# A change to a kernel

A Trainium2 kernel in raw Bass for eight cores. Each change is traced through the code before it is run; then its result is given, and at the end why.

## The inputs

From the reference program:

~~~python
D_MODEL = 1024
BATCH = 8
SEQ = 2048
DEPTH = 1
DEC_BATCH = 128
DEC_SEQ = 8
D_MIX = D_MODEL
D_A = D_MIX // 2
D_B = D_MIX - D_A
HEAD_A = 128
H_A = D_A // HEAD_A
DK = HEAD_A
DV = HEAD_A
HEAD_B = 128
H_B = D_B // HEAD_B
CHUNK_A = 64
CHUNK_B = 128
D_IN = 4 * D_A + 3 * D_B
EPS = 1e-6
def setup_inputs(seed: int = 0) -> dict:
    key = jax.random.key(seed)
    ks = jax.random.split(key, 14)
    f32 = jnp.float32
    x_prompt = jax.random.normal(ks[0], (BATCH, SEQ, D_MODEL), f32)
    x_sample = jax.random.normal(ks[1], (DEC_BATCH, DEC_SEQ, D_MODEL), f32)
    state_hgrn = 0.3 * jax.random.normal(ks[2], (DEPTH, DEC_BATCH, H_A, DK, DV), f32)
    norm_g = 1.0 + 0.02 * jax.random.normal(ks[3], (DEPTH, D_MODEL), f32)
    w_in = jax.random.normal(ks[4], (DEPTH, D_MODEL, D_IN), f32) * D_MODEL ** -0.5
    lb_logits = 0.5 * jax.random.normal(ks[5], (DEPTH + 1, D_A), f32)
    hgrn_norm_g = 1.0 + 0.02 * jax.random.normal(ks[6], (DEPTH, D_A), f32)
    sgu_ln_g = 1.0 + 0.02 * jax.random.normal(ks[7], (DEPTH, D_B), f32)
    sgu_ln_b = 0.02 * jax.random.normal(ks[8], (DEPTH, D_B), f32)
    w_s = jax.random.normal(ks[9], (DEPTH, H_B, CHUNK_B, CHUNK_B), f32) * CHUNK_B ** -0.5
    b_s = 1.0 + 0.1 * jax.random.normal(ks[10], (DEPTH, H_B, CHUNK_B), f32)
    w_out = jax.random.normal(ks[11], (DEPTH, D_MIX, D_MODEL), f32) * D_MIX ** -0.5
    final_norm_g = 1.0 + 0.02 * jax.random.normal(ks[12], (D_MODEL,), f32)
    return {"x_prompt": x_prompt, "x_sample": x_sample, "state_hgrn": state_hgrn,
            "norm_g": norm_g, "w_in": w_in, "lb_logits": lb_logits,
            "hgrn_norm_g": hgrn_norm_g, "sgu_ln_g": sgu_ln_g, "sgu_ln_b": sgu_ln_b,
            "w_s": w_s, "b_s": b_s, "w_out": w_out, "final_norm_g": final_norm_g}
~~~

## The kernel

This version passes the check below. Parts that the changes do not touch are left out, as marked.

~~~python
import numpy as np
import ml_dtypes
from contextlib import ExitStack
import concourse.bass as bass
import concourse.mybir as mybir
from concourse.bass_utils import run_bass_kernel_spmd
F32 = mybir.dt.float32
BF16 = mybir.dt.bfloat16
U8 = mybir.dt.uint8
AF = mybir.ActivationFunctionType
ALU = mybir.AluOpType
EPS = 1e-6
# ... lines 13 to 16 left out
D = 1024
DIN = 3584
# ... lines 19 to 23 left out
SI = 2
# ... lines 25 to 27 left out
class Waits:
# ... lines 29 to 31 left out
    def wait_ge(self, sem, value):
        if value > self.met.get(sem, 0):
            self.met[sem] = value
            self.e.wait_ge(sem, value)
def hs(h):
    return slice(128 * h, 128 * h + 128)
def f2(a):
    return a.rearrange("p h t -> p (h t)")
# ... lines 40 to 43 left out
def build_nc():
    nc = bass.Bass("TRN2", target_bir_lowering=False)
    def din(name, shape, dt=F32):
        return nc.dram_tensor(name, list(shape), dt, kind="ExternalInput").ap()
    def dout(name, shape, dt=F32):
        return nc.dram_tensor(name, list(shape), dt, kind="ExternalOutput").ap()
# ... lines 50 to 75 stand in the diff
    ss_o = dout("ss_o", [16, 4, 128, 128])
    vp_o = dout("vp_o", [128, 512])
    vs_o = dout("vs_o", [128, 512])
    def x_rows(i):
        n = TILE_N[i]
        return xs if i == SI else xp[128 * n:128 * n + 128, :]
    def y_rows(i):
        n = TILE_N[i]
        return ys if i == SI else yp[128 * n:128 * n + 128, :]
    with ExitStack() as es:
        def sb(name, shape, dt=F32):
            return es.enter_context(nc.sbuf_tensor(name, list(shape), dt))
        def sbn(n, name, shape, dt=F32):
            return [sb("%s%d" % (name, k), shape, dt) for k in range(n)]
        def sem(name):
            return es.enter_context(nc.semaphore(name))
        banks = [es.enter_context(nc.psum_tensor("bank%d" % k, [128, 512], F32)) for k in range(8)]
        w_in_sb = sb("w_in_sb", [128, 8, DIN], BF16)
        w_out_sb = sb("w_out_sb", [128, 8, D], BF16)
        xin = sbn(2, "xin", [128, D])
# ... lines 96 to 98 left out
        Tt = sb("Tt", [128, 4, 256])
        kk = sb("kk", [128, 4, 256], BF16)
        bb = sb("bb", [128, 4, 256])
# ... lines 102 to 115 left out
        gv = sbn(2, "gv", [128, 512])
# ... lines 117 to 119 left out
        mhalf = sb("mhalf", [128, 4])
        sTm = sbn(3, "sTm", [128, 512], BF16)
# ... lines 122 to 130 left out
        res = sbn(2, "res", [128, D])
        ssx = sbn(2, "ssx", [128, 1])
        rsx = sbn(2, "rsx", [128, 1])
        ssf = sbn(2, "ssf", [128, 1])
# ... lines 135 to 152 stand in the diff
        ones1 = sb("ones1", [1, 128])
        WcTb = sb("WcTb", [128, 512], BF16)
        WbdTb = sb("WbdTb", [128, 512], BF16)
        C_P = sb("C_P", [128, 512])
        C_S = sb("C_S", [128, 512])
        s0buf = sbn(3, "s0buf", [128, 512])
        s0b = sbn(2, "s0b", [128, 512], BF16)
        KhTm = sbn(2, "KhTm", [128, 512], BF16)
# ... lines 161 to 172 stand in the diff
               s0buf[0][:], s0buf[1][:], s0buf[2][:],
               f32view(Qt[1], "p h t -> p (h t)"), f32view(Kt[1], "p h t -> p (h t)"), f32view(Kh[1], "p h t -> p (h t)"),
               f32view(sza[1], "p h t -> p (h t)"), f32view(gu[1], "p h t -> p (h t)"), f32view(szb[1], "p h t -> p (h t)"),
# ... lines 176 to 190 stand in the diff
        a_F, a_Q, a_ZA, a_ZB, a_U, a_V, v_I = (sem(n) for n in ("a_F", "a_Q", "a_ZA", "a_ZB", "a_U", "a_V", "v_I"))
        v_kk, a_ln, v_scan, v_rcol, a_ercol, v_E, a_dcol, a_en, a_ep, v_dcS, g_Q, g_K, g_Kh = (sem(n) for n in (
            "v_kk", "a_ln", "v_scan", "v_rcol", "a_ercol", "v_E", "a_dcol", "a_en", "a_ep", "v_dcS", "g_Q", "g_K", "g_Kh"))
        v_bn, g_vpow, v_vrs, a_vhat, a_vout, v_vout = (sem(n) for n in ("v_bn", "g_vpow", "v_vrs", "a_vhat", "a_vout", "v_vout"))
        t_sc, v_sTm, t_kT, v_KhT, v_Spb, t_o, t_u, v_S = (sem(n) for n in ("t_sc", "v_sTm", "t_kT", "v_KhT", "v_Spb", "t_o", "t_u", "v_S"))
        a_osq, v_rso, g_rso, v_on, t_m, v_t1, g_Pm, g_mixB = (sem(n) for n in ("a_osq", "v_rso", "g_rso", "v_on", "t_m", "v_t1", "g_Pm", "g_mixB"))
        t_onT, v_mixA, t_out, v_res, a_fsq, v_rsf, g_rsf, a_fsc, g_y = (sem(n) for n in (
            "t_onT", "v_mixA", "t_out", "v_res", "a_fsq", "v_rsf", "g_rsf", "a_fsc", "g_y"))
        a_s0b, v_KhTm, t_q, t_uq, v_snew, a_oT, t_oT = (sem(n) for n in ("a_s0b", "v_KhTm", "t_q", "t_uq", "v_snew", "a_oT", "t_oT"))
# ... lines 200 to 204 left out
        def tensor(e):
            w = Waits(e)
            freed = {}
            turn = [0]
            def take(bank):
                if bank in freed:
                    w.wait_ge(*freed[bank])
            def proj_bank(key):
                bk = turn[0] % 3
                turn[0] += 1
                bank_of[key] = bk
# ... lines 216 to 245 stand in the diff
                    mm = e.transpose(pb[:, hs(c)], xn[:, hs(c)], idb[:])
                mm.then_inc(t_xT, 1)
                freed[bk] = (v_hT, i + 1)
            def feat(g, r, bp, full, read):
                n = tok(r)
                bk = proj_bank((g, r, bp))
# ... lines 252 to 256 left out
                for bl in range(2):
                    col = 512 * g + 128 * (2 * bp + bl)
                    for c in range(8):
                        mm = e.matmul(banks[bk][:, bl * n:(bl + 1) * n], w_in_sb[:, c, col:col + 128], hT[r % 2][:, c, 0:n],
                                      start=(c == 0), stop=(c == 7))
                mm.then_inc(full, 1)
                freed[bk] = (read, 2 * r + bp + 1)
            def rows(g, i, full, read):
                r, j = ROUND_OF[i]
                bk = proj_bank((g, i))
# ... lines 267 to 270 left out
                for c in range(8):
                    mm = e.matmul(banks[bk][:], hT[r % 2][:, c, 128 * j:128 * j + 128], w_in_sb[:, c, 512 * g:512 * g + 512],
# ... lines 273 to 275 left out
            def scores(i):
# ... lines 277 to 281 left out
                for h in range(4):
                    e.matmul(banks[3][0:64, hs(h)], Kv[:, h, t0:t0 + 64], Qv[:, h, t0:t0 + 128], start=True, stop=True)
                    mm = e.matmul(banks[3][64:128, 128 * h + 64:128 * h + 128], Kv[:, h, t0 + 64:t0 + 128],
# ... lines 285 to 291 left out
                for h in range(4):
                    mm = e.transpose(pb[:, hs(h)], Khv[:, h, t0:t0 + 128], idb[:])
                mm.then_inc(t_kT, 1)
                freed[5] = (v_KhT, i + 1)
            def o_u(i):
# ... lines 297 to 303 left out
                for h in range(4):
                    e.matmul(banks[ob][:, hs(h)], Qv[:, h, 128 * j:128 * j + 128], Spb[i % 2][:, hs(h)], start=True, stop=False)
                    mm = e.matmul(banks[ob][:, hs(h)], sTm[i % 2][:, hs(h)], Vt[i % 4][:, hs(h)], start=False, stop=True)
                mm.then_inc(t_o, 1)
# ... lines 308 to 310 left out
                for h in range(4):
                    mm = e.matmul(banks[5][:, hs(h)], KhT[i % 2][:, hs(h)], Vt[i % 4][:, hs(h)], start=True, stop=True)
                mm.then_inc(t_u, 1)
                freed[5] = (v_S, oset(i))
            def o_sample():
                take(4)
                w.wait_ge(v_sTm, SI + 1)
                w.wait_ge(v_I, SI + 1)
                for h in range(4):
                    e.matmul(banks[4][:, hs(h)], Vt[SI][:, hs(h)], sTm[2][:, hs(h)], start=(h == 0), stop=False, skip_group_check=True)
            def state_q(q):
                Qv = fm(Qt[SR], 128)
                w.wait_ge(a_s0b, q + 1)
                for h in range(4):
                    mm = e.matmul(banks[4][:, 128 * h + 8 * q:128 * h + 8 * q + 8], s0b[q % 2][:, hs(h)], Qv[:, h, 8 * q:8 * q + 8],
                                  start=False, stop=(q == 15 and h == 3), skip_group_check=True)
                mm.then_inc(t_q, 1)
                bk = 5 if q % 2 == 0 else 3
                take(bk)
                w.wait_ge(v_KhTm, q + 1)
                for h in range(4):
                    mm = e.matmul(banks[bk][:, hs(h)], KhTm[q % 2][:, hs(h)], Vt[SI][:, hs(h)], start=True, stop=True)
                mm.then_inc(t_uq, 1)
# ... lines 334 to 339 stand in the diff
                freed[4] = (v_on, SI + 1)
            def mix(i):
                Wb = WbdTb if i == SI else WcTb
                take(3)
                w.wait_ge(a_vhat, i + 1)
                for h in range(4):
                    mm = e.matmul(banks[3][:, hs(h)], vhat[i % 4][:, hs(h)], Wb[:, hs(h)], start=True, stop=True)
                mm.then_inc(t_m, 1)
                freed[3] = (v_t1, i + 1)
            def onT(i):
# ... lines 350 to 352 left out
                for h in range(4):
                    mm = e.transpose(pb[:, hs(h)], on[i % 2][:, hs(h)], idb[:])
                mm.then_inc(t_onT, 1)
                freed[7] = (v_mixA, i + 1)
            def out(i, hf):
                bk = 7 if hf == 0 else 3
# ... lines 359 to 363 left out
                for c in range(8):
                    mm = e.matmul(banks[bk][:], mixT[i % 2][:, c, :], w_out_sb[:, c, 512 * hf:512 * hf + 512], start=(c == 0), stop=(c == 7))
                mm.then_inc(t_out, 1)
                freed[bk] = (v_res, 2 * i + hf + 1)
            def F(r, bp):
                feat(G_F, r, bp, t_F, a_F)
            def Q(r, bp):
                feat(G_Q, r, bp, t_Q, a_Q)
            def ZA(r, bp):
                feat(G_ZA, r, bp, t_ZA, a_ZA)
            def ZB(r, bp):
                feat(G_ZB, r, bp, t_ZB, a_ZB)
            def U(r, bp):
                feat(G_U, r, bp, t_U, a_U)
            def V(i):
# ... lines 379 to 387 stand in the diff
            F(2, 0), onT(1), F(2, 1), scores(2), Q(2, 0), out(1, 0), Q(2, 1), o_sample(), state_q(0), ZA(2, 0), out(1, 1), xT(5)
            ZA(2, 1), state_q(1), ZB(2, 0), ZB(2, 1), state_q(2), U(2, 0), U(2, 1), state_q(3), xT(6), V(3)
# ... lines 390 to 412 left out
        def scalar(e):
            w = Waits(e)
            def cast(gi):
                for c in range(0, 8, 2):
                    k = 8 * gi + c
# ... lines 418 to 424 stand in the diff
                        e.activation(w_out_sb[:, c, 512 * hf:512 * hf + 512], wst[k % NSLOT], AF.Copy).then_inc(a_cast, 1)
            def xsq(i):
                w.wait_ge(d_xin[i % 2], 16 * (i // 2 + 1))
                w.wait_ge(t_xT, i)
                e.activation(xn[:], xin[i % 2][:], AF.Square, accum_out=ssx[i % 2][:]).then_inc(a_xsq, 1)
            def src(key, n):
                return banks[bank_of[key]][:, 0:2 * n]
            def F(r, bp):
                w.wait_ge(t_F, 2 * r + bp + 1)
                w.wait_ge(v_scan, r)
                e.activation(half(Tt, tok(r), bp), src((G_F, r, bp), tok(r)), AF.Tanh, scale=0.5).then_inc(a_F, 1)
            def ln(r):
                Tv = fm(Tt, tok(r))
                w.wait_ge(v_kk, r + 1)
                for h in range(4):
                    op = e.activation(Tv[:, h, :], Tv[:, h, :], AF.Ln, scale=lncol[:, h, 0:1], bias=lncol[:, h, 1:2])
                op.then_inc(a_ln, 1)
            def Q(r, bp):
                w.wait_ge(t_Q, 2 * r + bp + 1)
                w.wait_ge(g_Q, r)
                e.activation(half(qs, tok(r), bp), src((G_Q, r, bp), tok(r)), AF.Silu).then_inc(a_Q, 1)
            def ZA(r, bp):
                w.wait_ge(t_ZA, 2 * r + bp + 1)
                w.wait_ge(v_cast, NCAST if r == 1 else 0)
                if r >= 2:
                    w.wait_ge(v_mixA, TILES[r - 2][-1] + 1)
                e.activation(half(sza[r % 2], tok(r), bp), src((G_ZA, r, bp), tok(r)), AF.Silu).then_inc(a_ZA, 1)
            def ZB(r, bp):
                w.wait_ge(t_ZB, 2 * r + bp + 1)
                if r >= 2:
                    w.wait_ge(g_Pm, TILES[r - 2][-1] + 1)
                e.activation(half(szb[r % 2], tok(r), bp), src((G_ZB, r, bp), tok(r)), AF.Silu).then_inc(a_ZB, 1)
# ... lines 457 to 475 left out
            def U(r, bp):
                w.wait_ge(t_U, 2 * r + bp + 1)
                e.activation(half(gu[r % 2], tok(r), bp), src((G_U, r, bp), tok(r)), AF.Gelu_apprx_tanh).then_inc(a_U, 1)
# ... lines 479 to 483 left out
            def vh(i):
# ... lines 485 to 487 left out
                e.activation(vhat[i % 4][:], gv[i % 2][:], AF.Identity, scale=vrs[i % 2][:, 0:1], bias=vrs[i % 2][:, 1:2]).then_inc(a_vhat, 1)
                if i in (SI, NT_ALL - 1):
                    w.wait_ge(a_vhat, i + 1)
                    e.activation(gv[i % 2][:], gv[i % 2][:], AF.Identity, scale=vrs[i % 2][:, 0:1], bias=vrs[i % 2][:, 1:2]).then_inc(a_vout, 1)
# ... lines 492 to 502 left out
            def s0c(q):
# ... lines 504 to 506 left out
                e.activation(s0b[q % 2][:], s0buf[q % 3][:], AF.Copy).then_inc(a_s0b, 1)
            def oT():
                w.wait_ge(t_q, 16)
                w.wait_ge(d_so[1], 16 * 5)
                e.activation(oT_sb[:], banks[4][:], AF.Copy).then_inc(a_oT, 1)
            def fsq(i):
                w.wait_ge(v_res, 2 * i + 2)
                w.wait_ge(t_out, 2 * i + 2)
                e.activation(mixT[i % 2][:].rearrange("p c t -> p (c t)"), res[i % 2][:], AF.Square, accum_out=ssf[i % 2][:]).then_inc(a_fsq, 1)
# ... lines 516 to 529 stand in the diff
            U(1, 0), U(1, 1), gvv(2), vh(2), osq(1), fsq(0), fsc(0)
            F(2, 0), F(2, 1), xsq(5), ln(2), Q(2, 0), Q(2, 1), s0c(0), ZA(2, 0), ZA(2, 1), s0c(1), ZB(2, 0), fsq(1), xsq(6), ZB(2, 1), s0c(2)
            exps(2), U(2, 0), fsc(1), U(2, 1), s0c(3), gvv(3)
# ... lines 533 to 541 left out
            for r in range(3, NR):
# ... lines 543 to 545 left out
                F(r, 0), F(r, 1)
                if r + 1 < NR:
                    xsq(TILES[r + 1][0])
                ln(r), Q(r, 0), Q(r, 1), ZA(r, 0), ZA(r, 1), ZB(r, 0)
                if r + 1 < NR:
                    xsq(TILES[r + 1][1])
                ZB(r, 1), exps(r), U(r, 0), U(r, 1), osq(a), gvv(c), fsq(z), vh(c), gvv(d), fsc(z), vh(d), osq(b), fsq(a), fsc(a)
            z, (a, b) = TILES[NR - 2][-1], TILES[NR - 1]
# ... lines 554 to 561 stand in the diff
                e.tensor_scalar(lncol[:, :, 2], lncol[:, :, 1], 0.25, -0.25, ALU.mult, ALU.add).then_inc(v_lb, 1)
# ... lines 563 to 579 stand in the diff
                    w.wait_ge(d_w[k % NSLOT], 16 * (k // NSLOT + 1))
                    if gi < 7:
                        g = W_ORDER[gi]
                        e.tensor_scalar(w_in_sb[:, c, 512 * g:512 * g + 512], wst[k % NSLOT], ngc[:, c:c + 1], None, ALU.mult).then_inc(v_cast, 1)
                    else:
                        hf = gi - 7
                        e.tensor_copy(w_out_sb[:, c, 512 * hf:512 * hf + 512], wst[k % NSLOT]).then_inc(v_cast, 1)
            def xT(i):
                r, j = ROUND_OF[i]
                w.wait_ge(t_xT, i + 1)
                pb = banks[bank_of[("xT", i)]][:].bitcast(BF16)
                e.tensor_copy(hT[r % 2][:, :, 128 * j:128 * j + 128], pb.rearrange("p (c t) -> p c t", c=8)).then_inc(v_hT, 1)
            def kks(r):
                Tv, kv = fm(Tt, tok(r)), fm(kk, tok(r))
                w.wait_ge(a_F, 2 * r + 2)
                w.wait_ge(g_K, r)
                w.wait_ge(v_lb, 5)
                for h in range(4):
                    op = e.tensor_scalar(kv[:, h, :], Tv[:, h, :], lncol[:, h, 2:3], lncol[:, h, 3:4], ALU.mult, ALU.add)
                op.then_inc(v_kk, 1)
# ... lines 600 to 607 stand in the diff
                    e.tensor_copy(rcol[:], bb4[:, :, :, 63]).then_inc(v_rcol, 1)
# ... lines 609 to 615 stand in the diff
                w.wait_ge(v_rcol, k)
                w.wait_ge(g_Kh, r)
                bb4 = bb[:].rearrange("p h (j t) -> p h j t", j=2)
                E4 = E1[:].rearrange("p h (j t) -> p h j t", j=2)
                e.tensor_tensor(E4, bb4, rcol[:].unsqueeze(3).to_broadcast([128, 4, 2, 128]), ALU.subtract).then_inc(v_E, 1)
# ... lines 621 to 624 left out
            def bn(i):
                w.wait_ge(a_V, i + 1)
                e.bn_stats(stat[i % 2][:], gv[i % 2][:]).then_inc(v_bn, 1)
# ... lines 628 to 634 left out
                e.tensor_scalar(vrs[i % 2][:, 0:1], mv[i % 2][:, 1:2], EPS, None, ALU.add).then_inc(v_bn, 1)
            def vr(i):
                w.wait_ge(g_vpow, i + 1)
                e.scalar_tensor_tensor(vrs[i % 2][:, 1:2], mv[i % 2][:, 0:1], -1.0, vrs[i % 2][:, 0:1], ALU.mult, ALU.mult).then_inc(v_vrs, 1)
            def vout(i):
                k = 1 if i == SI else 2
                w.wait_ge(a_vout, k)
                e.tensor_tensor(gv[i % 2][:], gv[i % 2][:], g_bc[:], ALU.mult).then_inc(v_vout, 1)
                w.wait_ge(v_vout, 2 * k - 1)
                e.tensor_tensor(gv[i % 2][:], gv[i % 2][:], b_bc[:], ALU.add).then_inc(v_vout, 1)
            def I(i):
                w.wait_ge(t_I, i + 1)
                if i >= 4 and i - 4 != SI:
                    w.wait_ge(t_u, oset(i - 4))
                if i - 4 == SI:
                    w.wait_ge(t_uq, 16)
# ... lines 651 to 660 stand in the diff
                if i - 2 == SI:
                    w.wait_ge(v_KhTm, 16)
                e.tensor_copy(KhT[i % 2][:], banks[5][:, 256:512].bitcast(BF16)).then_inc(v_KhT, 1)
# ... lines 664 to 670 stand in the diff
                    w.wait_ge(t_o, oset(i) - 2)
                e.tensor_tensor(Spb[i % 2][:].rearrange("k (h v) -> k h v", h=4), Sst[:].rearrange("k (h v) -> k h v", h=4),
                                ercol[r % 2][:, :, j:j + 1].to_broadcast([128, 4, 128]), ALU.mult).then_inc(v_Spb, 1)
# ... lines 674 to 681 left out
            def khm(q):
                w.wait_ge(v_KhT, SI + 1)
                if q >= 2:
                    w.wait_ge(t_uq, q - 1)
                e.tensor_scalar(KhTm[q % 2][:], KhT[SI % 2][:], mcol[:, q:q + 1], None, ALU.mult).then_inc(v_KhTm, 1)
            def snew(q):
                bk = 5 if q % 2 == 0 else 3
# ... lines 689 to 691 left out
                for h in range(4):
                    e.scalar_tensor_tensor(s0buf[q % 3][:, hs(h)], s0buf[q % 3][:, hs(h)], dcolS[:, h, q:q + 1], banks[bk][:, hs(h)],
                                           ALU.mult, ALU.add).then_inc(v_snew, 1)
            def rs(i):
                w.wait_ge(a_osq, i + 1)
                e.tensor_scalar(rso[i % 2][:], sso[i % 2][:], 1.0 / 128, EPS, ALU.mult, ALU.add).then_inc(v_rso, 1)
            def onn(i):
                ob = 4 if i % 2 == 0 else 6
                w.wait_ge(g_rso, i + 1)
                e.tensor_tensor(on[i % 2][:].rearrange("t (h v) -> t h v", h=4), banks[ob][:].rearrange("t (h v) -> t h v", h=4),
                                rso[i % 2][:].unsqueeze(2).to_broadcast([128, 4, 128]), ALU.mult).then_inc(v_on, 1)
            def t1f(i):
                Cc = C_S if i == SI else C_P
                w.wait_ge(t_m, i + 1)
                w.wait_ge(a_cS, 1)
# ... lines 707 to 722 left out
            def add(i, hf):
                bk = 7 if hf == 0 else 3
# ... lines 725 to 727 left out
                    w.wait_ge(d_y[i % 2], 16 * (i // 2))
                e.tensor_tensor(res[i % 2][:, 512 * hf:512 * hf + 512], banks[bk][:], xres[i % 2][:, 512 * hf:512 * hf + 512], ALU.add).then_inc(v_res, 1)
# ... lines 730 to 737 stand in the diff
            mixA(1), sc(2), kks(2), add(1, 0), khm(0), snew(0), scan(2), add(1, 1), xT(5), khm(1), snew(1), rf(1), khm(2), snew(2), E(2)
            khm(3), snew(3), xT(6), khm(4), snew(4), bn(3), khm(5), snew(5), vr(3), khm(6), snew(6), khm(7), snew(7), khm(8), snew(8), bn(4)
# ... lines 740 to 742 left out
            rs(2), onn(2), t1f(2)
# ... lines 744 to 760 left out
        def gpsimd(e):
            w = Waits(e)
            def xnn(i):
                w.wait_ge(a_xsq, i + 1)
                e.tensor_scalar(rsx[i % 2][:], ssx[i % 2][:], 1.0 / D, EPS, ALU.mult, ALU.add).then_inc(g_xn, 1)
                w.wait_ge(g_xn, 3 * i + 1)
                e.tensor_tensor(rsx[i % 2][:], rsx[i % 2][:], mhalf[:, 0:1], ALU.pow).then_inc(g_xn, 1)
                w.wait_ge(g_xn, 3 * i + 2)
                e.tensor_scalar(xn[:], xin[i % 2][:], rsx[i % 2][:], 1.0, ALU.mult, ALU.mult).then_inc(g_xn, 1)
            def qkh(r):
                n, G = (128, 8) if r == SR else (256, 128)
                Qv, Kv, Khv = fm(Qt[r % 2], n), fm(Kt[r % 2], n), fm(Kh[r % 2], n)
                E1v, bv = fm(E1, n), fm(bb, n)
                w.wait_ge(a_Q, 2 * r + 2)
                w.wait_ge(a_ep, r + 1)
                if r == SR:
                    w.wait_ge(a_cast, NCAST)
                    w.wait_ge(v_cast, NCAST)
                elif r >= 2:
                    z = TILES[r - 2][-1]
                    if r - 2 == SR:
                        w.wait_ge(t_q, 16)
                    else:
                        w.wait_ge(t_o, oset(z))
                e.tensor_tensor(f2(Qv), f2(fm(qs, n)), f2(E1v), ALU.mult).then_inc(g_Q, 1)
                w.wait_ge(v_kk, r + 1)
                w.wait_ge(a_en, r + 1)
                e.tensor_tensor(f2(Kv), f2(fm(kk, n)), f2(bv), ALU.mult).then_inc(g_K, 1)
                if r == SR:
                    w.wait_ge(v_dcS, 1)
                w.wait_ge(g_K, r + 1)
                e.tensor_tensor(Khv.rearrange("p h (j t) -> p h j t", t=G), Kv.rearrange("p h (j t) -> p h j t", t=G),
                                E1v.rearrange("p h (j t) -> p h j t", t=G)[:, :, :, G - 1:G].to_broadcast([128, 4, n // G, G]), ALU.mult).then_inc(g_Kh, 1)
            def vpow(i):
                w.wait_ge(v_bn, 3 * i + 3)
                e.tensor_tensor(vrs[i % 2][:, 0:1], vrs[i % 2][:, 0:1], mhalf[:, 0:1], ALU.pow).then_inc(g_vpow, 1)
            def rpow(i):
                w.wait_ge(v_rso, i + 1)
                e.tensor_tensor(rso[i % 2][:], rso[i % 2][:], mhalf[:], ALU.pow).then_inc(g_rso, 1)
            def fpow(i):
                w.wait_ge(v_rsf, i + 1)
                e.tensor_tensor(rsf[i % 2][:], rsf[i % 2][:], mhalf[:, 0:1], ALU.pow).then_inc(g_rsf, 1)
            def yg(i):
                w.wait_ge(a_fsc, i + 1)
                e.tensor_tensor(res[i % 2][:], res[i % 2][:], gf_bc[:], ALU.mult).then_inc(g_y, 1)
            def mixB(i):
                r, j = ROUND_OF[i]
                n = tok(r)
                sl = slice(128 * j, 128 * j + 128)
                w.wait_ge(a_U, 2 * r + 2)
                w.wait_ge(a_ZB, 2 * r + 2)
                e.tensor_tensor(Pm[i % 2][:].rearrange("p (h t) -> p h t", h=4), fm(gu[r % 2], n)[:, :, sl], fm(szb[r % 2], n)[:, :, sl], ALU.mult).then_inc(g_Pm, 1)
                w.wait_ge(v_t1, i + 1)
                w.wait_ge(g_Pm, i + 1)
                w.wait_ge(a_cast, NCAST)
                w.wait_ge(v_cast, NCAST)
# ... lines 817 to 832 stand in the diff
                z = TILES[r - 2][-1]
                a, b = TILES[r - 1]
                c, d = TILES[r]
                if r + 1 < NR:
                    xnn(TILES[r + 1][0]), xnn(TILES[r + 1][1])
                qkh(r), rpow(a), vpow(c), fpow(z), vpow(d), yg(z), mixB(a), rpow(b), mixB(b), fpow(a), yg(a)
            z, (a, b) = TILES[NR - 2][-1], TILES[NR - 1]
            rpow(a), fpow(z), yg(z), mixB(a), rpow(b), mixB(b), fpow(a), yg(a), fpow(b), yg(b)
        def sync(e):
# ... lines 842 to 852 stand in the diff
            def weights(gi):
                for c in range(8):
                    k = 8 * gi + c
                    if k >= NSLOT:
                        p = k - NSLOT
                        w.wait_ge(a_cast if p % 2 == 0 else v_cast, p // 2 + 1)
                    if gi < 7:
                        g = W_ORDER[gi]
                        ld(wst[k % NSLOT], w_in[128 * c:128 * c + 128, 512 * g:512 * g + 512], d_w[k % NSLOT])
                    else:
                        hf = gi - 7
                        ld(wst[k % NSLOT], w_out[128 * c:128 * c + 128, 512 * hf:512 * hf + 512], d_w[k % NSLOT])
# ... lines 865 to 870 left out
            def st(i):
                w.wait_ge(g_y, i + 1)
                ld(y_rows(i), res[i % 2][:], d_y[i % 2])
            def s0l(q):
# ... lines 875 to 878 left out
                ld(s0buf[q % 3][:].rearrange("k (h v) -> k h v", h=4), s0[q].rearrange("h k v -> k h v"), d_s0[q % 3])
# ... lines 880 to 900 stand in the diff
            xl(5), xr(2), st(0), s0l(0), s0l(1), xl(6), s0l(2)
# ... lines 902 to 931 left out
            w.wait_ge(d_vs, 16)
            w.wait_ge(d_vp, 16)
            w.wait_ge(d_sp, 16)
# ... lines 935 to 942 left out
def _consts():
# ... lines 944 to 965 stand in the diff
    x_prompt, x_sample, state_hgrn = f32(x_prompt), f32(x_sample), f32(state_hgrn)
    if "nc" not in _CACHE:
# ... lines 968 to 978 stand in the diff
    for b in range(NCORES):
        mp = dict(shared)
        mp["xp"] = x_prompt[b]
        mp["xs"] = x_sample[16 * b:16 * b + 16].reshape(128, D)
# ... lines 983 to 994 left out
~~~

## The check

Each version is built for the chip and then run in the instruction-level simulator with its race detector on. The run must end, and the outputs must be finite and agree with the reference within bounds. A version can fail by a data race, a semaphore race, a deadlock, NaN or inf, wrong values, a read of memory that it has not written, or a refusal by the build. The simulator fills memory that was never written with NaN and refuses most reads of bytes that still belong to an earlier tile.

## Change 1, to the kernel above

~~~diff
--- before.py
+++ after.py
@@ -50,26 +50,19 @@
     xp = din("xp", [SEQ, D])
     xs = din("xs", [128, D])
     s0 = din("s0", [16, 4, 128, 128])
-    norm_g = din("norm_g", [D])
     w_in = din("w_in", [D, DIN])
-    lb_logits = din("lb_logits", [2, 512])
-    hgrn_g = din("hgrn_g", [512])
+    w_out = din("w_out", [D, D])
+    par_d = din("par", [128, 40])
+    spat_d = din("spat", [128, 1024])
+    smask_d = din("smask", [128, 256])
+    bs_d = din("bs", [1, 1024])
     ln_g = din("ln_g", [512])
     ln_b = din("ln_b", [512])
-    w_s = din("w_s", [4, 128, 128])
-    b_s = din("b_s", [4, 128])
-    w_out = din("w_out", [D, D])
     fin_g = din("fin_g", [D])
     c_idb = din("c_idb", [128, 128], BF16)
     c_idf = din("c_idf", [128, 128])
-    c_maskP = din("c_maskP", [128, 512], U8)
-    c_maskS = din("c_maskS", [128, 512], U8)
-    c_maskPf = din("c_maskPf", [128, 128])
-    c_BDf = din("c_BDf", [128, 128])
-    c_resetP = din("c_resetP", [128, 1024], BF16)
-    c_resetS = din("c_resetS", [128, 128], BF16)
-    c_R8 = din("c_R8", [8, 128])
-    c_mcol = din("c_mcol", [128, 16])
+    c_mask = din("c_mask", [128, 1024], U8)
+    c_reset = din("c_reset", [128, 1152], BF16)
     yp = dout("yp", [SEQ, D])
     ys = dout("ys", [128, D])
     sp_o = dout("sp_o", [4, 128, 128])
@@ -135,18 +128,14 @@
         rsf = sbn(2, "rsf", [128, 1])
         idb = sb("idb", [128, 128], BF16)
         idf = sb("idf", [128, 128])
-        maskP = sb("maskP", [128, 512], U8)
-        maskS = sb("maskS", [128, 512], U8)
-        BDf = sb("BDf", [128, 128])
-        resetP = sb("resetP", [128, 1024], BF16)
-        resetS = sb("resetS", [128, 128], BF16)
-        R8 = sb("R8", [8, 128])
-        mcol = sb("mcol", [128, 16])
-        ngc = sb("ngc", [128, 8])
-        lbl = sb("lbl", [128, 2, 4])
+        mask = sb("mask", [128, 1024], U8)
+        maskP, maskS = mask[:, 0:512], mask[:, 512:1024]
+        reset = sb("reset", [128, 1152], BF16)
+        resetP, resetS = reset[:, 0:1024], reset[:, 1024:1152]
+        par = sb("par_sb", [128, 40])
+        ngc, ghn, gln, mcol = par[:, 0:8], par[:, 16:20], par[:, 20:24], par[:, 24:40]
+        lbl = par[:, 8:16].rearrange("p (r h) -> p r h", r=2)
         lncol = sb("lncol", [128, 4, 4])
-        ghn = sb("ghn", [128, 4])
-        gln = sb("gln", [128, 4])
         gf_bc = sb("gf_bc", [128, D])
         g_bc = sb("g_bc", [128, 512])
         b_bc = sb("b_bc", [128, 512])
@@ -161,12 +150,9 @@
         oT_sb = s0buf[1]
         bsrow = gv[0][0:1, :]
         bsrowS = gv[1][0:1, :]
-        Z8 = xin[0][0:8, 512:1024].rearrange("p (h t) -> p h t", h=4)
-        Wt = res[0][:, 0:512]
-        WcT32 = res[0][:, 512:1024]
-        WbdT32 = res[1][:, 0:512]
-        maskPf = res[1][:, 512:640]
-        beta_bc = xin[0][:, 0:512]
+        WcT32 = res[0][:, 0:512]
+        WbdT32 = res[0][:, 512:1024]
+        smask = res[1][:, 0:256]
         def f32view(t, pat):
             return t[:].rearrange(pat).bitcast(F32)
         wst = [xres[0][:, 0:512], xres[0][:, 512:1024], xres[1][:, 0:512], xres[1][:, 512:1024],
@@ -176,15 +162,15 @@
                f32view(mixT[0], "p c t -> p (c t)"), f32view(mixT[1], "p c t -> p (c t)")]
         NSLOT = len(wst)
         NCAST = 36
-        d_const, d_cols, d_vp, d_vs, d_sp = (sem(n) for n in ("d_const", "d_cols", "d_vp", "d_vs", "d_sp"))
+        d_idb, d_par, d_prep, d_const, d_vp, d_vs, d_sp = (sem(n) for n in ("d_idb", "d_par", "d_prep", "d_const", "d_vp", "d_vs", "d_sp"))
         d_xin = [sem("d_xin%d" % k) for k in range(2)]
         d_xres = [sem("d_xres%d" % k) for k in range(2)]
         d_y = [sem("d_y%d" % k) for k in range(2)]
         d_s0 = [sem("d_s0_%d" % k) for k in range(3)]
         d_so = [sem("d_so_%d" % k) for k in range(3)]
         d_w = [sem("d_w%d" % k) for k in range(NSLOT)]
-        g_zero, v_lb, a_lb, t_wtr, v_wc, t_wtile, v_wbd, t_cP, a_cP, t_cS, a_cS = (sem(n) for n in (
-            "g_zero", "v_lb", "a_lb", "t_wtr", "v_wc", "t_wtile", "v_wbd", "t_cP", "a_cP", "t_cS", "a_cS"))
+        g_one, g_zero, v_lb, a_lb, v_wc, t_cP, a_cP, t_cS, a_cS = (sem(n) for n in (
+            "g_one", "g_zero", "v_lb", "a_lb", "v_wc", "t_cP", "a_cP", "t_cS", "a_cS"))
         a_cast, v_cast = sem("a_cast"), sem("v_cast")
         a_xsq, g_xn, t_xT, v_hT = (sem(n) for n in ("a_xsq", "g_xn", "t_xT", "v_hT"))
         t_F, t_Q, t_ZA, t_ZB, t_U, t_V, t_I = (sem("t_" + n) for n in ("F", "Q", "ZA", "ZB", "U", "V", "I"))
@@ -216,30 +202,18 @@
                 take(bk)
                 return bk
             def prepare():
-                w.wait_ge(d_const, 256)
-                for h in range(4):
-                    mm = e.transpose(banks[3][:, hs(h)], Wt[:, hs(h)], idf[:])
-                mm.then_inc(t_wtr, 1)
-                w.wait_ge(d_cols, 144)
-                for h in range(4):
-                    mm = e.matmul(banks[4][:, hs(h)], Z8[:, h, :], R8[:], start=True, stop=True)
-                mm.then_inc(t_wtile, 1)
-                w.wait_ge(g_zero, 3)
-                w.wait_ge(v_wc, 5)
-                for h in range(4):
-                    o = banks[5][:, hs(h)]
-                    e.matmul(o, beta_bc[:, hs(h)], WcT32[:, hs(h)], start=True, stop=False)
-                    mm = e.matmul(o, ones1[:], bsrow[:, hs(h)], start=False, stop=True)
-                mm.then_inc(t_cP, 1)
-                w.wait_ge(v_wbd, 5)
-                for h in range(4):
-                    o = banks[6][:, hs(h)]
-                    e.matmul(o, beta_bc[:, hs(h)], WbdT32[:, hs(h)], start=True, stop=False)
-                    mm = e.matmul(o, ones1[:], bsrowS[:, hs(h)], start=False, stop=True)
-                mm.then_inc(t_cS, 1)
-                freed[3], freed[4], freed[5], freed[6] = (v_wc, 5), (v_wbd, 5), (a_cP, 1), (a_cS, 1)
+                w.wait_ge(g_one, 2)
+                w.wait_ge(v_wc, 4)
+                for bk, W32, row, done in ((5, WcT32, bsrow, t_cP), (6, WbdT32, bsrowS, t_cS)):
+                    for h in range(4):
+                        o = banks[bk][:, hs(h)]
+                        e.matmul(o, b_bc[:, hs(h)], W32[:, hs(h)], start=True, stop=False)
+                        mm = e.matmul(o, ones1[:], row[:, hs(h)], start=False, stop=True)
+                    mm.then_inc(done, 1)
+                freed[5], freed[6] = (a_cP, 1), (a_cS, 1)
             def xT(i):
                 bk = proj_bank(("xT", i))
+                w.wait_ge(d_idb, 16)
                 w.wait_ge(g_xn, 3 * (i + 1))
                 pb = banks[bk][:].bitcast(BF16)
                 for c in range(8):
@@ -334,6 +308,7 @@
                 freed[bk] = (v_snew, 4 * (q + 1))
             def o_turn():
                 w.wait_ge(a_oT, 1)
+                w.wait_ge(d_const, 96)
                 for h in range(4):
                     mm = e.transpose(banks[4][:, hs(h)], oT_sb[:, hs(h)], idf[:])
                 mm.then_inc(t_oT, 1)
@@ -379,9 +354,8 @@
                 rows(G_V, i, t_V, a_V)
             def I(i):
                 rows(G_I, i, t_I, v_I)
-            prepare()
             xT(0), xT(1)
-            F(0, 0), F(0, 1), Q(0, 0), Q(0, 1), ZA(0, 0), xT(2), ZA(0, 1), ZB(0, 0), ZB(0, 1), U(0, 0), U(0, 1)
+            F(0, 0), F(0, 1), Q(0, 0), Q(0, 1), prepare(), ZA(0, 0), xT(2), ZA(0, 1), ZB(0, 0), ZB(0, 1), U(0, 0), U(0, 1)
             V(0), V(1), I(0), I(1)
             F(1, 0), scores(0), F(1, 1), o_u(0), Q(1, 0), Q(1, 1), xT(3), ZA(1, 0), ZA(1, 1), scores(1), ZB(1, 0), ZB(1, 1)
             xT(4), U(1, 0), U(1, 1), V(2), o_u(1), mix(0), I(2), onT(0), mix(1), out(0, 0), out(0, 1)
@@ -418,7 +392,7 @@
                     w.wait_ge(d_w[k % NSLOT], 16 * (k // NSLOT + 1))
                     if gi < 7:
                         g = W_ORDER[gi]
-                        w.wait_ge(d_cols, 144)
+                        w.wait_ge(d_par, 16)
                         e.activation(w_in_sb[:, c, 512 * g:512 * g + 512], wst[k % NSLOT], AF.Copy, scale=ngc[:, c:c + 1]).then_inc(a_cast, 1)
                     else:
                         hf = gi - 7
@@ -516,14 +490,15 @@
             def fsc(i):
                 w.wait_ge(g_rsf, i + 1)
                 e.activation(res[i % 2][:], res[i % 2][:], AF.Copy, scale=rsf[i % 2][:]).then_inc(a_fsc, 1)
+            def spatial_bias():
+                w.wait_ge(t_cP, 1)
+                e.activation(C_P[:], banks[5][:], AF.Copy).then_inc(a_cP, 1)
+                w.wait_ge(t_cS, 1)
+                e.activation(C_S[:], banks[6][:], AF.Copy).then_inc(a_cS, 1)
             w.wait_ge(v_lb, 1)
             e.activation(lncol[:, :, 1], lncol[:, :, 0], AF.Tanh, scale=0.5).then_inc(a_lb, 1)
-            w.wait_ge(t_cP, 1)
-            e.activation(C_P[:], banks[5][:], AF.Copy).then_inc(a_cP, 1)
-            w.wait_ge(t_cS, 1)
-            e.activation(C_S[:], banks[6][:], AF.Copy).then_inc(a_cS, 1)
             xsq(0), xsq(1)
-            cast(0), cast(1), F(0, 0), cast(2), F(0, 1), ln(0), Q(0, 0), cast(3), xsq(2), Q(0, 1), ZA(0, 0), cast(4), ZA(0, 1)
+            cast(0), F(0, 0), cast(1), F(0, 1), cast(2), ln(0), Q(0, 0), cast(3), xsq(2), Q(0, 1), spatial_bias(), ZA(0, 0), cast(4), ZA(0, 1)
             ZB(0, 0), cast(5), ZB(0, 1), exps(0), U(0, 0), cast(6), U(0, 1), gvv(0), vh(0), gvv(1), vh(1)
             cast(7), cast(8)
             F(1, 0), F(1, 1), xsq(3), ln(1), Q(1, 0), Q(1, 1), ZA(1, 0), ZA(1, 1), ZB(1, 0), osq(0), xsq(4), ZB(1, 1), exps_sample()
@@ -554,8 +529,8 @@
             osq(a), fsq(z), fsc(z), osq(b), fsq(a), fsc(a), fsq(b), fsc(b)
         def vector(e):
             w = Waits(e)
-            def prepare():
-                w.wait_ge(d_cols, 144)
+            def bounds():
+                w.wait_ge(d_par, 16)
                 e.tensor_tensor(lncol[:, :, 0], lbl[:, 0, :], lbl[:, 1, :], ALU.subtract).then_inc(v_lb, 1)
                 w.wait_ge(a_lb, 1)
                 e.tensor_scalar(lncol[:, :, 3], lncol[:, :, 1], -0.25, 0.25, ALU.mult, ALU.add).then_inc(v_lb, 1)
@@ -563,17 +538,14 @@
                 e.tensor_scalar(lncol[:, :, 0], lncol[:, :, 1], -0.25, 0.25, ALU.mult, ALU.add).then_inc(v_lb, 1)
                 w.wait_ge(v_lb, 4)
                 e.tensor_scalar(lncol[:, :, 1], lncol[:, :, 1], 0.25, 0.75, ALU.mult, ALU.add).then_inc(v_lb, 1)
-                w.wait_ge(d_const, 256)
-                w.wait_ge(t_wtr, 1)
-                for h in range(4):
-                    e.tensor_tensor(WcT32[:, hs(h)], banks[3][:, hs(h)], maskPf, ALU.mult).then_inc(v_wc, 1)
-                w.wait_ge(v_wc, 4)
-                e.tensor_copy(WcTb[:], WcT32).then_inc(v_wc, 1)
-                w.wait_ge(t_wtile, 1)
-                for h in range(4):
-                    e.tensor_tensor(WbdT32[:, hs(h)], banks[4][:, hs(h)], BDf[:], ALU.mult).then_inc(v_wbd, 1)
-                w.wait_ge(v_wbd, 4)
-                e.tensor_copy(WbdTb[:], WbdT32).then_inc(v_wbd, 1)
+            def spatial():
+                w.wait_ge(d_prep, 64)
+                for k, (W32, Wb) in enumerate(((WcT32, WcTb), (WbdT32, WbdTb))):
+                    W3 = W32.rearrange("s (h t) -> s h t", h=4)
+                    m = smask[:, hs(k)].unsqueeze(1).to_broadcast([128, 4, 128])
+                    e.tensor_tensor(W3, W3, m, ALU.mult).then_inc(v_wc, 1)
+                    w.wait_ge(v_wc, 2 * k + 1)
+                    e.tensor_copy(Wb[:], W32).then_inc(v_wc, 1)
             def cast(gi):
                 for c in range(1, 8, 2):
                     k = 8 * gi + c
@@ -600,8 +572,9 @@
             def scan(r):
                 w.wait_ge(a_ln, r + 1)
                 w.wait_ge(g_K, r)
+                w.wait_ge(d_const, 96)
                 if r != SR:
-                    e.tensor_tensor_scan(f2(bb[:]), resetP[:], f2(Tt[:]), 0.0, ALU.mult, ALU.add).then_inc(v_scan, 1)
+                    e.tensor_tensor_scan(f2(bb[:]), resetP, f2(Tt[:]), 0.0, ALU.mult, ALU.add).then_inc(v_scan, 1)
                     w.wait_ge(v_scan, r + 1)
                     bb4 = bb[:].rearrange("p h (j t) -> p h j t", j=2)
                     w.wait_ge(a_ercol, r if r <= SR else r - 1)
@@ -609,7 +582,7 @@
                 else:
                     Tv, bv = fm(Tt, 128), fm(bb, 128)
                     for h in range(4):
-                        op = e.tensor_tensor_scan(bv[:, h, :], resetS[:], Tv[:, h, :], 0.0, ALU.mult, ALU.add)
+                        op = e.tensor_tensor_scan(bv[:, h, :], resetS, Tv[:, h, :], 0.0, ALU.mult, ALU.add)
                     op.then_inc(v_scan, 1)
             def E(r):
                 k = r if r > SR else r + 1
@@ -651,10 +624,10 @@
                 e.tensor_copy(Vt[i % 4][:], banks[bank_of[(G_I, i)]][:]).then_inc(v_I, 1)
             def sc(i):
                 w.wait_ge(t_sc, i + 1)
-                w.wait_ge(g_zero, 7)
+                w.wait_ge(g_zero, 5)
                 if i != SI and i >= 2:
                     w.wait_ge(t_o, oset(i - 2) if i - 2 != SI else oset(1))
-                e.copy_predicated(sTm[2 if i == SI else i % 2][:], (maskS if i == SI else maskP)[:], banks[3][:]).then_inc(v_sTm, 1)
+                e.copy_predicated(sTm[2 if i == SI else i % 2][:], maskS if i == SI else maskP, banks[3][:]).then_inc(v_sTm, 1)
                 w.wait_ge(t_kT, i + 1)
                 if i >= 2 and i - 2 != SI:
                     w.wait_ge(t_u, oset(i - 2))
@@ -664,7 +637,7 @@
             def spb(i):
                 r, j = ROUND_OF[i]
                 k = r if r > SR else r + 1
-                w.wait_ge(g_zero, 7)
+                w.wait_ge(g_zero, 5)
                 w.wait_ge(a_ercol, k)
                 w.wait_ge(v_S, oset(i) - 1)
                 if oset(i) >= 3:
@@ -730,8 +703,8 @@
             def rf(i):
                 w.wait_ge(a_fsq, i + 1)
                 e.tensor_scalar(rsf[i % 2][:], ssf[i % 2][:], 1.0 / D, EPS, ALU.mult, ALU.add).then_inc(v_rsf, 1)
-            prepare()
-            cast(0), cast(1), xT(0), xT(1), cast(2), kks(0), cast(3), scan(0), cast(4), xT(2), cast(5), E(0), cast(6)
+            bounds()
+            xT(0), xT(1), cast(0), cast(1), kks(0), cast(2), spatial(), scan(0), cast(3), cast(4), xT(2), cast(5), E(0), cast(6)
             bn(0), vr(0), bn(1), vr(1), I(0), I(1), cast(7), cast(8)
             sc(0), kks(1), spb(0), upd(0), scan(1), xT(3), rs(0), sc(1), dcs(), onn(0), xT(4), spb(1), upd(1), bn(2), vr(2), t1f(0), vout(2)
             rs(1), I(2), onn(1), mixA(0), t1f(1), add(0, 0), add(0, 1), rf(0)
@@ -817,16 +790,16 @@
                 if i >= 2:
                     w.wait_ge(a_fsq, i - 1)
                 e.tensor_tensor(mixT[i % 2][:, 4:8, :].rearrange("p h t -> p (h t)"), t1[i % 2][:], Pm[i % 2][:], ALU.mult).then_inc(g_mixB, 1)
-            e.memset(mhalf[:], -0.5).then_inc(g_zero, 1)
-            e.memset(ones1[:], 1.0).then_inc(g_zero, 1)
+            e.memset(mhalf[:], -0.5).then_inc(g_one, 1)
+            e.memset(ones1[:], 1.0).then_inc(g_one, 1)
+            w.wait_ge(g_one, 2)
+            xnn(0), xnn(1)
             e.memset(sTm[0][:], 0.0).then_inc(g_zero, 1)
             e.memset(sTm[1][:], 0.0).then_inc(g_zero, 1)
             e.memset(sTm[2][:], 0.0).then_inc(g_zero, 1)
             e.memset(Sst[:, 0:256], 0.0).then_inc(g_zero, 1)
             e.memset(Sst[:, 256:512], 0.0).then_inc(g_zero, 1)
-            w.wait_ge(d_const, 256)
-            w.wait_ge(g_zero, 7)
-            xnn(0), xnn(1), xnn(2), qkh(0), vpow(0), vpow(1)
+            xnn(2), qkh(0), vpow(0), vpow(1)
             xnn(3), rpow(0), xnn(4), qkh(1), vpow(2), mixB(0), rpow(1), mixB(1), fpow(0), yg(0)
             xnn(5), fpow(1), xnn(6), qkh(2), yg(1), vpow(3), vpow(4), rpow(2), mixB(2)
             for r in range(3, NR):
@@ -842,11 +815,7 @@
             w = Waits(e)
             def ld(o, i_, s):
                 e.dma_start(out=o, in_=i_).then_inc(s, 16)
-            def cols(o, i_):
-                e.dma_start(out=o, in_=i_, allow_slow_non_contiguous=True).then_inc(d_cols, 16)
             def xl(i):
-                if i == 0:
-                    w.wait_ge(t_cS, 1)
                 if i >= 2:
                     w.wait_ge(g_xn, 3 * (i - 1))
                 ld(xin[i % 2][:], x_rows(i), d_xin[i % 2])
@@ -880,21 +849,21 @@
             def s0s(q):
                 w.wait_ge(v_snew, 4 * (q + 1))
                 ld(ss_o[q].rearrange("h k v -> k h v"), s0buf[q % 3][:].rearrange("k (h v) -> k h v", h=4), d_so[q % 3])
-            for o, i_ in ((idb[:], c_idb), (idf[:], c_idf), (maskP[:], c_maskP), (maskS[:], c_maskS), (BDf[:], c_BDf), (resetP[:], c_resetP),
-                          (resetS[:], c_resetS), (R8[:], c_R8), (mcol[:], c_mcol), (gf_bc[:], fin_g.partition_broadcast(128)),
-                          (g_bc[:], ln_g.partition_broadcast(128)), (b_bc[:], ln_b.partition_broadcast(128)),
-                          (bsrow, b_s.rearrange("h t -> (h t)").unsqueeze(0)), (maskPf, c_maskPf), (beta_bc, ln_b.partition_broadcast(128)),
-                          (Wt.rearrange("p (h s) -> p h s", h=4), w_s.rearrange("h t s -> t h s"))):
+            ld(par[:], par_d, d_par)
+            xl(0)
+            ld(idb[:], c_idb, d_idb)
+            xl(1)
+            weights(0)
+            ld(reset[:], c_reset, d_const)
+            weights(1)
+            for o, i_ in ((res[0][:], spat_d), (smask, smask_d), (gv[0][0:1, :], bs_d[:, 0:512]), (gv[1][0:1, :], bs_d[:, 512:1024])):
+                ld(o, i_, d_prep)
+            ld(b_bc[:], ln_b.partition_broadcast(128), d_const)
+            xl(2)
+            weights(2), weights(3)
+            for o, i_ in ((mask[:], c_mask), (gf_bc[:], fin_g.partition_broadcast(128)), (g_bc[:], ln_g.partition_broadcast(128)), (idf[:], c_idf)):
                 ld(o, i_, d_const)
-            cols(ngc[:], norm_g.rearrange("(c p) -> p c", p=128))
-            cols(lbl[:], lb_logits.rearrange("r (h k) -> k r h", k=128))
-            cols(ghn[:], hgrn_g.rearrange("(h v) -> v h", v=128))
-            cols(gln[:], ln_g.rearrange("(h e) -> e h", e=128))
-            for h in range(4):
-                cols(Z8[:, h, :].rearrange("t (j s) -> t j s", j=16), w_s[h, 0:8, 0:8].unsqueeze(1).broadcast_to([8, 16, 8]))
-            cols(bsrowS.rearrange("o (h j t) -> o h j t", h=4, j=16), b_s[:, 0:8].unsqueeze(1).broadcast_to([4, 16, 8]).unsqueeze(0))
-            xl(0), xl(1)
-            weights(0), weights(1), weights(2), weights(3), xl(2), weights(4), weights(5), weights(6), weights(7), weights(8)
+            weights(4), weights(5), weights(6), weights(7), weights(8)
             xr(0), xl(3), xl(4), xr(1)
             w.wait_ge(v_vout, 2)
             ld(vs_o, gv[SI % 2][:], d_vs)
@@ -944,22 +913,24 @@
     p = np.arange(128)
     tri = (p[:, None] <= p[None, :])
     same = (p[:, None] // 8 == p[None, :] // 8) & (p[:, None] % 8 <= p[None, :] % 8)
-    c = {}
-    c["c_idb"] = np.eye(128, dtype=np.float32).astype(ml_dtypes.bfloat16)
-    c["c_idf"] = np.eye(128, dtype=np.float32)
-    c["c_maskP"] = np.ascontiguousarray(np.tile(tri.astype(np.uint8), (1, 4)))
-    c["c_maskS"] = np.ascontiguousarray(np.tile(same.astype(np.uint8), (1, 4)))
-    c["c_maskPf"] = tri.astype(np.float32)
-    c["c_BDf"] = same.astype(np.float32)
-    rp = np.ones((128, 1024), np.float32)
-    rp[:, ::128] = 0
-    c["c_resetP"] = rp.astype(ml_dtypes.bfloat16)
-    rs = np.ones((128, 128), np.float32)
-    rs[:, ::8] = 0
-    c["c_resetS"] = rs.astype(ml_dtypes.bfloat16)
-    c["c_R8"] = (np.arange(8)[:, None] == (p[None, :] % 8)).astype(np.float32)
-    c["c_mcol"] = (p[:, None] // 8 == np.arange(16)[None, :]).astype(np.float32)
-    return c
+    rst = np.ones((128, 1152), np.float32)
+    rst[:, 0:1024:128] = 0
+    rst[:, 1024::8] = 0
+    return {
+        "c_idb": np.eye(128, dtype=np.float32).astype(ml_dtypes.bfloat16),
+        "c_idf": np.eye(128, dtype=np.float32),
+        "c_mask": np.ascontiguousarray(np.concatenate([np.tile(tri, (1, 4)), np.tile(same, (1, 4))], 1).astype(np.uint8)),
+        "smask": np.ascontiguousarray(np.concatenate([tri, same], 1).astype(np.float32)),
+        "c_reset": rst.astype(ml_dtypes.bfloat16),
+    }
+def _columns(norm_g, lb_logits, hgrn_g, ln_g):
+    p = np.arange(128)
+    return np.ascontiguousarray(np.concatenate([
+        norm_g.reshape(8, 128).T, lb_logits.reshape(8, 128).T, hgrn_g.reshape(4, 128).T, ln_g.reshape(4, 128).T,
+        (p[:, None] // 8 == np.arange(16)[None, :]).astype(np.float32)], 1))
+def _spatial(w_s):
+    wt = w_s.transpose(2, 0, 1)
+    return np.ascontiguousarray(np.concatenate([wt.reshape(128, 512), np.tile(wt[0:8, :, 0:8], (16, 1, 16)).reshape(128, 512)], 1))
 def kernel(x_prompt, x_sample, state_hgrn, norm_g, w_in, lb_logits, hgrn_norm_g,
            sgu_ln_g, sgu_ln_b, w_s, b_s, w_out, final_norm_g):
     f32 = lambda a: np.ascontiguousarray(np.asarray(a, dtype=np.float32))
@@ -968,11 +939,12 @@
         _CACHE["nc"] = build_nc()
     nc = _CACHE["nc"]
     consts = _consts()
+    w_s, b_s = f32(w_s).reshape(4, 128, 128), f32(b_s).reshape(4, 128)
     shared = {
-        "norm_g": f32(norm_g).reshape(D), "w_in": f32(w_in).reshape(D, DIN), "lb_logits": f32(lb_logits).reshape(2, 512),
-        "hgrn_g": f32(hgrn_norm_g).reshape(512), "ln_g": f32(sgu_ln_g).reshape(512), "ln_b": f32(sgu_ln_b).reshape(512),
-        "w_s": f32(w_s).reshape(4, 128, 128), "b_s": f32(b_s).reshape(4, 128), "w_out": f32(w_out).reshape(D, D),
-        "fin_g": f32(final_norm_g).reshape(D),
+        "w_in": f32(w_in).reshape(D, DIN), "w_out": f32(w_out).reshape(D, D),
+        "par": _columns(f32(norm_g).reshape(D), f32(lb_logits).reshape(2, 512), f32(hgrn_norm_g).reshape(512), f32(sgu_ln_g).reshape(512)),
+        "spat": _spatial(w_s), "bs": np.ascontiguousarray(np.concatenate([b_s.reshape(1, 512), np.tile(b_s[:, 0:8], (1, 16)).reshape(1, 512)], 1)),
+        "ln_g": f32(sgu_ln_g).reshape(512), "ln_b": f32(sgu_ln_b).reshape(512), "fin_g": f32(final_norm_g).reshape(D),
     }
     shared.update(consts)
     in_maps = []
~~~

### Trace

1. The diff in order.
- Inputs: many small constants become `par` [128,40], `spat` [128,1024], `smask` [128,256], `bs` [1,1024], `c_mask` and `c_reset`.
- SBUF: `mask`, `reset` and `par` with views. `WcT32`, `WbdT32` fill `res[0]`; `smask` is in `res[1]`. `beta_bc` goes, and `b_bc` replaces it.
- Semaphores: new `d_idb`, `d_par`, `d_prep`, `g_one`; `d_cols`, `t_wtr`, `t_wtile`, `v_wbd` go.
- Tensor: `prepare()` has no transposes, uses banks 5 and 6, and moves after `Q(0, 1)`; `xT` waits `d_idb`; `o_turn` waits `d_const`.
- Scalar: `spatial_bias()` moves after `Q(0, 1)`; casts are reordered.
- Vector: `bounds()` and `spatial()` replace `prepare()`; `scan` waits `d_const, 96`; the `g_zero` threshold goes from 7 to 5.
- Gpsimd: memsets are split over `g_one` and `g_zero`, and the start wait on `d_const` goes.
- Sync: loads are reordered; `xl(0)` loses its `t_cS` wait.
- Host: `_columns` and `_spatial` pack the arrays.

2. Host layouts. `lb_logits.reshape(8, 128).T` gives column 4r+h, matching `par[:, 8:16].rearrange("p (r h) -> p r h", r=2)`. The widths 8+8+4+4+16 make 40. `_spatial` builds wt[s,h,t] of 512 columns, and its 8x8 corner tiled (16,1,16) gives [128,4,128]. `same` then keeps the diagonal blocks, and `tri` keeps s<=t. `bs` holds 512 + 512 values, loaded as two [1,512] rows. The `rst` zeros every 128 and every 8 match the old two arrays. Values agree.

3. DMA counts. `d_prep`: `res[0]`, `smask`, two `gv` rows, so 4 x 16 = 64, matching `w.wait_ge(d_prep, 64)`. `d_const`: `reset`, `b_bc`, then `mask`, `gf_bc`, `g_bc`, `idf`, so 6 x 16 = 96. Every wait asks for the whole total, so a mixture of partial increments cannot pass it.

4. `spatial()` counts. At k=0 the multiply makes `v_wc` 1, the wait is 1 and the copy makes 2. At k=1 the multiply makes 3, the wait is 3 and the copy makes 4. Tensor waits 4. `W3` and the broadcast `m` are both [128,4,128] in SBUF, both float32, starting at partition 0. This closes.

5. Could the new placement deadlock? Tensor turns: xT0 bank 0, xT1 bank 1, F00 bank 2, F01 bank 0, Q00 bank 1, Q01 bank 2 (waits `a_F` 1). Scalar reaches `F(0, 0)` after `cast(0)`. Vector `kks(0)` needs `a_F` 2, met after scalar `cast(1)`. Vector `cast(2)` needs `weights(2)`, behind `xl(2)`, which needs `g_xn` 3 from `xnn(0)`. `wst` has 4+3+3+3+2 = 15 slots. For k=31, p=16 needs `a_cast` 9, reached in scalar `cast(2)`; for k=39, p=24 needs `a_cast` 13, reached in scalar `cast(3)`. Neither casts behind `prepare()`: scalar meets `spatial_bias()` only after `Q(0, 1)` and `cast(3)`. `scan(0)` needs constants issued after `weights(3)`, all available by then. No cycle appears in these printed lines.

6. Does anything reuse the scratch too soon? `gv[0]` is next written by `gvv(0)` on scalar, after `spatial_bias()` waited `t_cP` and `t_cS`. `res[0]` is next written by `add(0, 0)`, far behind `t_out` from the tensor queue, where matmuls complete in program order. `smask` is read before `v_wc` 3. `xin[0]` no longer hosts `beta_bc`, so the removed `t_cS` wait has nothing left to protect. Banks 3 and 4 lose their preparation users, so the missing `freed[3]` and `freed[4]` entries are harmless.

7. Removed gpsimd wait on `d_const`: who covers `gf_bc` in `yg`? It waits `a_fsc`, which follows `v_res` from vector, issued after `scan(0)` waited `d_const, 96`. That closes through vector. `mask` in `sc`, `g_bc` in `vout` and `resetP` also stand behind that scan. `mcol` and the `ngc` of the vector casts stand behind `bounds()`'s `d_par`. `idf` has its own wait in `o_turn`; `idb` has one in `xT`. `mhalf` and `ones1` have `g_one` 2. `g_zero` has five memsets for threshold 5.

8. The moved read: `e.matmul(o, b_bc[:, hs(h)], W32[:, hs(h)], start=True, stop=False)`. Who orders `b_bc`? The writer is `ld(b_bc[:], ln_b.partition_broadcast(128), d_const)`. `prepare()` waits only `g_one, 2` and `v_wc, 4`. The `v_wc` increments come from `spatial()`, which waits `d_prep, 64`; `b_bc` is not among those four DMAs. The first vector wait on `d_const` is in `scan(0)`, listed after `spatial()`. The tensor queue's only new `d_const` wait is in `o_turn`, much later. `xT` waits `d_idb` and `g_xn`, neither of which stands for `b_bc`. The old code waited `d_const, 256` before reading `beta_bc`; that wait went with the block.

9. Could a later DMA on the same queue stand in for it? Vector `cast(2)` precedes `spatial()` and waits for `weights(2)` slots, issued after `b_bc`. In time this makes the data very likely present, so NaN is unlikely. The Trainium skill's DMA page says completion is not FIFO per issuing engine, and the kernel-author rule is the DMA's own completion semaphore. The same page says a semaphore write lands after earlier writes from that SDMA engine, so if both transfers spread over all 16 engines the bytes may in fact be ordered on the chip. That is an accident of shape. Whether the detector credits it is not shown; by semaphores alone, write and read are unordered.

10. Weighing. Counts, layouts, slot reuse and the dependency order close. The remaining fault is the fp32 matmul's read of `b_bc` with no wait on `d_const` ahead of it, while the broadcast DMA writes the same bytes. The forecast is a data race on `b_bc`, reported at `prepare()`; the doubt is the indirect cover by the later weight DMAs.

Verdict before the run: it fails with a data race (chance of passing: 21 in 100).

### Result

The version read memory that it had not written, or went out of bounds.

~~~text
RuntimeError: Attempt to read data for psum tensor bank3 (id: 4) accessed memory that's partially uninitialized
~~~

## Trying a fix

The message says that a read of `bank3` met unwritten bytes. In `scores(0)`, partitions 64 to 127 receive only columns 64 to 127 of each head, yet `sc(0)` passes all of `banks[3][:]` to `copy_predicated`. The mask discards the gap but does not prevent its read. The old `prepare()` filled bank 3 by transposes; the change deleted them and used banks 5 and 6. A full write of bank 3 must precede `scores(0)`. Moving the sample bias from bank 6 supplies it without another instruction; `o_u(1)` fills bank 6 itself. `freed[3]` must name `a_cS`; `scores` likely takes the bank in its left-out lines. Steps 8 and 9 also found `b_bc` read without a wait on its own semaphore, so `prepare()` gets `d_const` at 96.

~~~diff
--- before.py
+++ after.py
@@ -205,5 +205,6 @@
                 w.wait_ge(g_one, 2)
                 w.wait_ge(v_wc, 4)
-                for bk, W32, row, done in ((5, WcT32, bsrow, t_cP), (6, WbdT32, bsrowS, t_cS)):
+                w.wait_ge(d_const, 96)
+                for bk, W32, row, done in ((5, WcT32, bsrow, t_cP), (3, WbdT32, bsrowS, t_cS)):
                     for h in range(4):
                         o = banks[bk][:, hs(h)]
@@ -211,5 +212,5 @@
                         mm = e.matmul(o, ones1[:], row[:, hs(h)], start=False, stop=True)
                     mm.then_inc(done, 1)
-                freed[5], freed[6] = (a_cP, 1), (a_cS, 1)
+                freed[5], freed[3] = (a_cP, 1), (a_cS, 1)
             def xT(i):
                 bk = proj_bank(("xT", i))
@@ -495,5 +496,5 @@
                 e.activation(C_P[:], banks[5][:], AF.Copy).then_inc(a_cP, 1)
                 w.wait_ge(t_cS, 1)
-                e.activation(C_S[:], banks[6][:], AF.Copy).then_inc(a_cS, 1)
+                e.activation(C_S[:], banks[3][:], AF.Copy).then_inc(a_cS, 1)
             w.wait_ge(v_lb, 1)
             e.activation(lncol[:, :, 1], lncol[:, :, 0], AF.Tanh, scale=0.5).then_inc(a_lb, 1)
~~~

The four sample-bias products write every byte of bank 3 before `scores(0)`, and `a_cS` protects the copy out. The six `d_const` loads lie after `weights(3)`, whose last slot needs `a_cast` 9 from scalar `cast(2)`, ahead of `spatial_bias()`, so the new wait should not deadlock. The remaining risk is another unwritten bank region or a reuse in left-out lines. That risk is moderate. Chance of passing: 84 in 100.

The patched version passed the check.

The run confirms that bank 3 was the refused read and that the new wait does not deadlock; the patched version was not run on a chip. No run tested the `b_bc` wait alone, and it orders more than needed: 96 also covers four loads issued after `weights(3)`, where `d_prep` could carry `b_bc`. The sentence that puts all six `d_const` loads after `weights(3)` is false: `reset` is issued before `weights(1)` and `b_bc` before `weights(2)`. "A full write of bank 3 must precede" is too strong: filling the corner suffices. The `take(3)` in `scores` was a guess.

## Why change 1 failed

The deciding rule, that a version can fail by a read of memory that it has not written, comes from the check. It counts the elements that the predicate discards. Before the change the preparation transposes happened to meet it; the bias matmuls were already in banks 5 and 6.

The corner's content is never used: `tri` is zero for s ≥ 64, t < 64, so `sTm` keeps its memset zero. By the code a chip would not be harmed by this read (not run). The move of the sample bias to bank 3 therefore changes no output; it only meets the check's rule.

The trace in hindsight. Step 6 went wrong: "Banks 3 and 4 lose their preparation users, so the missing `freed[3]` and `freed[4]` entries are harmless." It checked ordering only and assumed that the removed writes left nothing on which a later read relied. Setting the printed partial write in `scores` beside the full `banks[3][:]` in `sc`, with `scores(0)` as bank 3's first remaining user, would have shown the hole.

The `b_bc` finding of steps 8 and 9 holds only this far: no wait on `d_const` stands ahead of the read, and `d_prep, 64` does not cover that DMA. The failing run stopped at `sc(0)`, which stands behind `prepare()` and `scores(0)`, so the detector had passed the `b_bc` read without a report. Step 10 was false in naming the `b_bc` read as the one remaining fault. The verdict was right that the version fails, but its data race was not the kind of failure reported.

To carry over. When a change removes setup writes to a PSUM bank or another on-chip tensor, or moves them elsewhere, list what the removed instructions wrote and compare every later read's full extent with the remaining writes ahead of it, including elements that a predicate discards.
